# A change to a kernel

A Trainium2 kernel in raw Bass. Each change is traced through the code before it is run; then its result is given, and at the end why.

## The inputs

From the reference program:

~~~python
D_MODEL = 1024
BATCH = 1
SEQ = 256
DEPTH = 1
HEAD_DIM = 64
Q_BLOCK = 128
EPS = 1e-6
NEG = -1e30
FORCE_SCORE = 1e4
SB_HEADS = 8
SB_W = SB_HEADS * HEAD_DIM
NSA_HEADS = 8
NSA_GROUPS = 2
NSA_HPG = NSA_HEADS // NSA_GROUPS
NSA_W = NSA_HEADS * HEAD_DIM
NSA_KV_W = NSA_GROUPS * HEAD_DIM
CMP_LEN = 32
CMP_STRIDE = 16
SEL_BLOCK = 64
SEL_TOPN = 4
WINDOW = 256
HGRN_HEADS = 4
HGRN_DK = 128
HGRN_DV = 128
HGRN_K_W = HGRN_HEADS * HGRN_DK
HGRN_V_W = HGRN_HEADS * HGRN_DV
HGRN_CHUNK = 64
N_BRANCH = 3
IN_SPLITS = (SB_W, SB_W, SB_W, NSA_W, 6 * NSA_KV_W, 3 * NSA_HEADS, HGRN_K_W, HGRN_K_W, HGRN_V_W, HGRN_V_W, N_BRANCH * D_MODEL)
IN_WIDTH = sum(IN_SPLITS)
PEER_HEADS = 8
PEER_NKEYS = 128
PEER_EXPERTS = PEER_NKEYS * PEER_NKEYS
PEER_TOPK = 16
PEER_QDIM = 128
PEER_TOK_CHUNK = 128
DEPTH_2 = 2
N_A_LAYERS = DEPTH_2 // 2
N_B_LAYERS = DEPTH_2 - N_A_LAYERS
D_FF = 256 * ((8 * D_MODEL // 3 + 255) // 256)
CONV_WIDTH = 3
N_HEADS = D_MODEL // (2 * HEAD_DIM)
def setup_inputs(seed=0):
    out = dict(first_inputs(seed))
    for name, value in second_inputs(seed + 1).items():
        if name != "x":
            out[name + "_2"] = value
    return out
def setup_inputs(seed=0):
    import zlib
    import numpy as np
    out = dict(_drawn_inputs(seed))
    spreads = {}
    factors = {'norm_mix': 3.025,
     'norm_ffn': 15.169,
     'hgrn_norm': 6.316,
     'g_kv_2': 3.285,
     'g_subln_2': 50.901,
     'nsa_cmp_pe': 5.588}
    for name, (base, spread) in spreads.items():
        noise = np.random.default_rng([zlib.crc32(name.encode()), seed]).standard_normal(out[name].shape)
        drawn = base * np.exp(spread * noise) if base else spread * noise
        out[name] = jnp.asarray(drawn.astype(out[name].dtype))
    for name, factor in factors.items():
        out[name] = (out[name] * factor).astype(out[name].dtype)
    return out
~~~

## The kernel

This version passes the check below. Parts that the changes do not touch are left out, as marked.

~~~python
from contextlib import ExitStack
import concourse.bass as bass
import concourse.mybir as mybir
import numpy as np
F32, F32R = mybir.dt.float32, mybir.dt.float32r
U32 = mybir.dt.uint32
ALU = mybir.AluOpType
ACT = mybir.ActivationFunctionType
AX = mybir.AxisListType
P = 128
T, D = 256, 1024
TT = T // P
KD = D // P
HD = 64
# ... lines 15 to 18 left out
PAIRS = SB_W // P
# ... lines 20 to 25 left out
HG_HEADS = 4
# ... lines 27 to 30 left out
PANEL = 2048
PC = 256
SLOTS = 3
PE_HEADS, PE_K, PE_KEYS = 8, 16, 128
GROUP = 4
GROUPS = PE_K // GROUP
ROW = 2 * D
DIAGS = 8
LAMBDA_INIT = 0.8 - 0.6 * float(np.exp(-0.3))
DIFF_HEADS = 8
# ... lines 41 to 43 left out
def plan_panels():
    plan = []
    def add(name, count, pieces=1, words=PANEL, banks=(0, 1), spare=0):
        for j in range(count):
            b = banks[j % len(banks)] if banks else None
            plan.append((name, pieces, words, b, (b is not None) + spare))
    add("sb", 6)
    add("nsa_q", 2, pieces=4)
    add("nsa_kv", 3)
    add("nsa_gate", 1, words=KD * N_GATES, banks=(1,))
    add("hg", 8, banks=(1,))
# ... lines 55 to 62 stand in the diff
            add(name, 2)
            add(name, 1, banks=())
        add(name, 1, banks=())
    ffn("ffn0")
# ... lines 67 to 79 left out
PLAN = plan_panels()
NP = len(PLAN)
FIRST = {}
for _p, _e in enumerate(PLAN):
    FIRST.setdefault(_e[0], _p)
BANK = [e[3] for e in PLAN]
WORDS = [e[2] for e in PLAN]
# ... lines 87 to 98 stand in the diff
GAIN = {n: KD * j for n, j in (("f0", 0), ("conv", 2), ("f1", 4), ("f2", 6), ("attn", 8), ("f3", 10))}
CMP_AT = KD * 12
GAIN.update(mix=P, peer=P + KD, kv=P + 2 * KD)
TAPS = P + 3 * KD
GAIN["diff"] = TAPS + CONV_W * KD
KEYS_AT = GAIN["diff"] + 1
assert CMP_AT + CMP_LEN == P
NORMS = [("mix", 2, 1 / D, 1.0), ("hg", 8, 1 / 128, 1.0), ("peer", 2, 1 / D, 1.0), ("final", 2, 1 / D, 1.0),
# ... lines 107 to 109 left out
         ("pa", 2, 1 / D, 1.0), ("f3", 2, 1 / D, 1.0), ("p3", 2, 1 / D, 0.5)]
NIDX = {n: k for k, (n, *_) in enumerate(NORMS)}
HEAD_NORMS = ("hg", "diff")
POSTS = [("p0", "conv"), ("pc", "f1"), ("p1", "kv"), ("p2", "attn"), ("pa", "f3"), ("p3", None)]
# ... lines 114 to 120 stand in the diff
SPREAD = ["hg", "peer", "final", "p0", "pc", "p1", "p2", "pa", "p3"]
X_AT = {n: TT * (2 + HALVES * k) for n, k in POST_AT.items()}
GAINS_AT = {n: TT * (1 + HALVES * k) for n, k in POST_AT.items()}
SUM_STEPS = [1 if n in ("pc", "pa") else 3 for n, _ in POSTS]
# ... lines 125 to 130 left out
def build(nc, io):
    ctx = ExitStack()
    with ctx:
        place = {}
        def sb(name, shape, dt=F32):
            place[name] = -(-nc.sbuf_base // 32) * 32
            return ctx.enter_context(nc.sbuf_tensor(name, shape, dt))
        def over(name, shape, at, skip=0, dt=F32):
            return nc.alloc_sbuf_tensor_at(name, shape, dt, offset=place[at] + skip)
        def sem(name):
            return ctx.enter_context(nc.semaphore(name))
        raw = [sb(f"raw{s}", [P, PANEL]) for s in range(SLOTS)]
        hi = [sb(f"hi{s}", [P, PANEL], F32R) for s in range(SLOTS)]
        lo = [sb(f"lo{s}", [P, PANEL], F32R) for s in range(SLOTS)]
        x = sb("x", [P, TT, D])
        xn = sb("xn", [P, TT, D])
        xh = sb("xh", [P, KD, T], F32R)
        xl = sb("xl", [P, KD, T], F32R)
        oh = sb("oh", [P, 3, PAIRS, T], F32R)
        ol = sb("ol", [P, 3, PAIRS, T], F32R)
        ah = sb("ah", [P, 2, T], F32R)
        al = sb("al", [P, 2, T], F32R)
        ident = sb("ident", [P, P])
        cols = sb("cols", [P, KEYS_AT + PE_KEYS])
        rowbuf = sb("rowbuf", [P, 3, P])
        gb = sb("gb", [P, D])
        minus_half = sb("minus_half", [P, 16])
        slopes = sb("slopes", [P, 8])
        ss = sb("ss", [P, len(NORMS), 16])
        rstd = sb("rstd", [P, len(NORMS), 16])
# ... lines 161 to 218 left out
        a_m = [xn[:, t, :].rearrange("p (l t) -> p l t", l=LEVELS) for t in range(TT)]
        m_t = carve(KD, T, at=mixer_base - CMP_LEN * HD)
        m_tmp = [carve(4, T, at=nsa_base + 4 * T * half) for half in range(2)]
        top[0] = 0
# ... lines 223 to 233 stand in the diff
        pe_s = carve(2, PE_KEYS)
        pe_cand = carve(PE_K, PE_K)
# ... lines 236 to 245 left out
        pe_q = arena[:, 0:PE_HEADS * T].rearrange("p (h t) -> p h t", h=PE_HEADS)
# ... lines 247 to 274 left out
        PS = ctx.enter_context(nc.psum_tensor("ps", [P, 4, 512], F32))
        ACC = ctx.enter_context(nc.psum_tensor("acc", [P, 4, 512], F32))
        def bank(b):
            return PS[:, b, :] if b < 4 else ACC[:, b - 4, :]
# ... lines 279 to 287 left out
        raw_ready = [sem(f"raw_ready{s}") for s in range(SLOTS)]
        spread_loaded = sem("spread_loaded")
        hi_done, lo_done = sem("hi_done"), sem("lo_done")
        panel_used = sem("panel_used")
        evacuated = sem("evacuated")
# ... lines 293 to 296 left out
        tile_turned, tile_hi, tile_lo = ([sem(f"tile_{w}{t}") for t in range(TT)] for w in ("turned", "hi", "lo"))
# ... lines 298 to 300 left out
        sumsq = [sem(f"sumsq{t}") for t in range(TT)]
        rstd_ready = [sem(f"rstd_ready{t}") for t in range(TT)]
        rows_ready = [sem(f"rows_ready{t}") for t in range(TT)]
        hg_sq, df_sq = sem("hg_sq"), sem("df_sq")
        rstd_step = sem("rstd_step")
        turned, turned_hi, turned_lo = sem("turned"), sem("turned_hi"), sem("turned_lo")
        x_updated = sem("x_updated")
        dve_step = sem("dve_step")
        gain_used = sem("gain_used")
# ... lines 310 to 322 left out
        h_scored, h_masked, h_cross, h_out, h_o_ready = sem("h_scored"), sem("h_masked"), sem("h_cross"), sem("h_out"), sem("h_o_ready")
        h_zero = sem("h_zero")
# ... lines 325 to 330 stand in the diff
        best_ready, exp_done, gelu_done, act_ready = sem("best_ready"), sem("exp_done"), sem("gelu_done"), sem("act_ready")
        ff_hi, ff_lo = sem("ff_hi"), sem("ff_lo")
# ... lines 333 to 337 left out
        def wait(eng, s, value):
            if not isinstance(value, int) or value > 0:
                eng.wait_ge(s, value)
# ... lines 341 to 353 left out
        def rows_1024(w, c, n=PC):
            return w[:, c:c + n].rearrange("(k p) n -> p k n", p=P)
        block = ctx.enter_context(nc.Block())
        @block.sync
        def _(sp):
            sp.dma_start(x[:, :, :], io["x"][0].rearrange("(t p) d -> p t d", p=P)).then_inc(x_loaded, 16)
            def load(p, src, m=0, i=0):
                wait(sp, lo_done, p + m * i - (SLOTS - 1))
                k = src.shape[1]
                sp.dma_start(raw[p % SLOTS][:, 0:k * src.shape[2]].rearrange("p (k n) -> p k n", k=k), src)\
                    .then_inc(raw_ready[p % SLOTS], 16)
# ... lines 365 to 369 left out
            for j in range(2):
                wait(sp, lo_done, p - (SLOTS - 1))
                dst = raw[p % SLOTS][:, :].rearrange("p (k q d) -> p k q d", k=KD, q=4)
                for q in range(4):
                    h = 2 * j + q // 2 + 4 * (q % 2)
                    sp.dma_start(dst[:, :, q, :], w_in_cols(C_NQ + h * HD, HD)).then_inc(raw_ready[p % SLOTS], 16)
# ... lines 376 to 385 left out
            for b, name in enumerate(("w_branch_sb", "w_branch_nsa", "w_branch_hgrn")):
# ... lines 387 to 389 left out
                for half in range(2):
                    wait(sp, lo_done, p - (SLOTS - 1))
                    dst = raw[p % SLOTS][:, :].rearrange("p (i n) -> p i n", i=PAIRS)
                    w = io[name][0, :, half * 512:(half + 1) * 512]
                    for a in range(2):
                        src = (w.rearrange("(a i d) n -> a d i n", a=2, d=HD) if b == 1 else
# ... lines 396 to 405 stand in the diff
                else:
                    sp.wait_ge(v_used, UNITS * PE_K)
                sp.dma_start(spare_raw.rearrange("p (k n) -> p k n", k=KD), src).then_inc(spare_ready, 16)
            def load_ffn(f, s, following):
                l, k = f // 2, f % 2
                gate, up, down = (io[f"w_ffn_{n}_2"][l, k] for n in ("gate", "up", "down"))
                p0 = FIRST[f"ffn{f}"]
                def down_rows(i):
# ... lines 414 to 419 stand in the diff
                with sp.Fori(1, FF_STEPS) as i:
                    load(p0 + 1, column(gate, i), 3, i - 1)
                    load(p0 + 2, column(up, i), 3, i - 1)
                    load(p0 + 3, down_rows(i - 1), 3, i - 1)
# ... lines 424 to 459 left out
        def _(pool):
# ... lines 461 to 473 left out
            def norm_tile(name, t):
                k = NIDX[name]
                _, w, scale, factor = NORMS[k]
                c = slice(t * w // TT, (t + 1) * w // TT)
                m, rs = ss[:, k, c], rstd[:, k, c]
                pool.wait_ge(*{"hg": (hg_sq, TT * HG_HEADS), "diff": (df_sq, TT * DIFF_HEADS)}.get(name, (sumsq[t], SUMS[name])))
                if name in HALVED:
                    g.tensor_scalar(m, m, ss[:, k, TT + t:TT + t + 1], BIAS[name], ALU.add, ALU.add).then_inc(rstd_step, 1)
                else:
                    g.tensor_scalar(m, m, scale / factor ** 2, EPS / factor ** 2, ALU.mult, ALU.add).then_inc(rstd_step, 1)
                rstd_steps[0] += 1
                pool.wait_ge(rstd_step, rstd_steps[0])
                g.tensor_tensor(rs, m, minus_half[:, c], ALU.pow).then_inc(rstd_ready[t], 1)
            def norm(name):
                for t in range(TT):
                    norm_tile(name, t)
# ... lines 490 to 520 left out
            g.dma_start(gb[:, 0:HG_W], io["hgrn_norm"].partition_broadcast(P).rearrange("p a n -> p (a n)")).then_inc(spread_loaded, 16)
# ... lines 522 to 533 left out
            for name, _ in POSTS[1:]:
                gain_free[name] = (gain_used, GAINS_AT[name])
            def load_gain(name):
                pool.wait_ge(*gain_free[name])
# ... lines 538 to 549 stand in the diff
                    g.tensor_copy(idx_now[:, own], pe_idx[:, bass.ds(n * PE_K + r * GROUP, GROUP)]).then_inc(idx_copied, 1)
                    pool.wait_ge(idx_copied, 2 * (GROUPS * n + r) + 1)
                    g.tensor_tensor(pool_carrier, minus_half[:, 0:1], minus_half[:, 0:1], ALU.mult).then_inc(idx_copied, 1)
# ... lines 553 to 560 left out
                norm_tile("f0", t)
# ... lines 562 to 593 left out
        def _(act):
            def split(p, m=0, i=0):
                s = p % SLOTS
                act.wait_ge(raw_ready[s], along(LANDED, p, m, i))
                wait(act, panel_used, p + m * i - (SLOTS - 1))
                nc.scalar.activation(hi[s][:, 0:WORDS[p]], raw[s][:, 0:WORDS[p]], ACT.Copy).then_inc(hi_done, 1)
            def evac(p, out, func=ACT.Copy, scale=1.0, in_=None, m=0, i=0):
                act.wait_ge(panel_used, p + m * i + 1)
                nc.scalar.activation(out, bank(BANK[p]) if in_ is None else in_, func, scale=scale).then_inc(evacuated, 1)
# ... lines 603 to 613 left out
            def norm_rows(name):
                k = NIDX[name]
                wait(act, turned, XBASE[name])
                nc.scalar.activation(xn[:, 0, :], x[:, 0, :], ACT.Square, accum_out=ss[:, k, 0:1]).then_inc(sumsq[0], 1)
                act.wait_ge(rstd_ready[1], k + 1)
                nc.scalar.activation(xn[:, 1, :], x[:, 1, :], ACT.Copy, scale=rstd[:, k, 1:2]).then_inc(rows_ready[1], 1)
            def turn(name, out, gain):
                for b in range((SEND[name] - SBASE[name]) // 2):
                    act.wait_ge(turned, XBASE[name] + b + 1)
                    src = (PS if name == "diff" else ACC)[:, b, :].rearrange("p (k t) -> p k t", k=2)
                    if gain is None:
                        nc.scalar.activation(out[:, 2 * b:2 * b + 2, :], src, ACT.Copy).then_inc(turned_hi, 2)
                        continue
                    for j in range(2):
                        c = GAIN[gain] + (2 * b + j if gain != "diff" else 0)
                        nc.scalar.activation(out[:, 2 * b + j, :], src[:, j, :], ACT.Copy, scale=cols[:, c:c + 1])\
                            .then_inc(turned_hi, 1)
# ... lines 631 to 765 left out
            def hg_head(i):
# ... lines 767 to 775 left out
                for t in range(TT):
                    wait(act, hg_sq, TT * i - 1 + t)
                    nc.scalar.activation(hg_dump[:, t, :], bank(2)[:, t * P:(t + 1) * P], ACT.Square,
                                         accum_out=ss[:, NIDX["hg"], i + t * HG_HEADS:i + t * HG_HEADS + 1]).then_inc(hg_sq, 1)
                nc.scalar.activation(hg_o[:, :, i * P:(i + 1) * P], bank(2)[:, 0:2 * P].rearrange("p (t v) -> p t v", t=TT), ACT.Copy).then_inc(h_o_ready, 1)
# ... lines 781 to 784 left out
            for p in range(m0 + 4, FIRST["w_out"]):
                split(p + 2)
                if BANK[p] is not None:
                    gate_evac(p)
                if p == m0 + 2 * MERGE_STEP - 1:
                    turn("hg", oh[:, 2, :, :], None)
# ... lines 791 to 817 stand in the diff
                    act.wait_ge(u_used, PE_K * n + GROUP * (r + 1))
                    nc.scalar.activation(pe_gelu[:, own], pe_h[:, own], ACT.Gelu).then_inc(gelu_done, 1)
                    act.wait_ge(act_ready, GROUPS * n + r + 1)
# ... lines 821 to 827 stand in the diff
                weights(n)
                best_exp(n + 2)
            weights(UNITS - 2)
            weights(UNITS - 1)
            def turn_tile(name, t, out=xh):
                for g, ks in enumerate(TILE_KS):
                    if name in TURN_AT:
                        act.wait_ge(tile_turned[t], TURN_AT[name] + g + 1)
                    else:
                        act.wait_ge(tile_lo[t], TILE_AT[name] - KD + ks[-1] + 1)
                    for k in ks:
                        c = GAIN[name] + k
                        nc.scalar.activation(out[:, k, t * P:(t + 1) * P], turned_tile(t, k), ACT.Copy, scale=cols[:, c:c + 1]).then_inc(tile_hi[t], 1)
            def split_spare(s):
                act.wait_ge(spare_ready, 16 * (s + 1))
                wait(act, spare_used, s)
                nc.scalar.activation(spare_hi, spare_raw, ACT.Copy).then_inc(spare_hi_done, 1)
# ... lines 845 to 919 left out
                turn_tile("f0", t)
# ... lines 921 to 923 left out
            turn_tile("conv", 1)
# ... lines 925 to 950 left out
            turn_tile("f1", 1)
            ffn(1, SPARE["kv"])
            post("p1", down_sums("p1", 1), out=kvh)
            turn_tile("kv", 1, kvh)
# ... lines 955 to 981 left out
            turn_tile("attn", 1)
# ... lines 983 to 1026 left out
            turn_tile("f3", 1)
# ... lines 1028 to 1030 left out
        def _(dve):
# ... lines 1032 to 1037 left out
            def split(p, m=0, i=0):
                s = p % SLOTS
                dve.wait_ge(hi_done, p + m * i + 1)
                v.tensor_tensor(lo[s][:, 0:WORDS[p]], raw[s][:, 0:WORDS[p]], hi[s][:, 0:WORDS[p]].bitcast(F32), ALU.subtract).then_inc(lo_done, 1)
            def square(rows, dump, out):
                return v.scalar_tensor_tensor(out=dump, in0=rows, scalar=1.0, in1=rows, op0=ALU.mult, op1=ALU.mult, accum_out=out)
            def norm_rows(name):
                k = NIDX[name]
                wait(dve, turned, XBASE[name])
                square(x[:, 1, :], xn[:, 1, :], ss[:, k, 1:2]).then_inc(sumsq[1], 1)
                dve.wait_ge(rstd_ready[0], k + 1)
                v.tensor_scalar(xn[:, 0, :], x[:, 0, :], rstd[:, k, 0:1], None, ALU.mult).then_inc(rows_ready[0], 1)
            def turn(name, out_hi, out_lo, gain):
                for b in range((SEND[name] - SBASE[name]) // 2):
                    dve.wait_ge(turned_hi, SBASE[name] + 2 * b + 2)
                    src = (PS if name == "diff" else ACC)[:, b, :].rearrange("p (k t) -> p k t", k=2)
                    for j in range(2):
                        c = GAIN[gain] + (2 * b + j if gain != "diff" else 0) if gain else 0
                        s = cols[:, c:c + 1] if gain else 1.0
                        v.scalar_tensor_tensor(out=out_lo[:, 2 * b + j, :], in0=src[:, j, :], scalar=s,
                                               in1=out_hi[:, 2 * b + j, :].bitcast(F32), op0=ALU.mult, op1=ALU.subtract).then_inc(turned_lo, 1)
# ... lines 1059 to 1107 left out
            def then(ins):
                NSA_LINKS[0] += 1
                ins.then_inc(n_chain, 1)
                dve.wait_ge(n_chain, NSA_LINKS[0])
# ... lines 1112 to 1191 left out
                def then(ins, n=1):
                    ins.then_inc(h_chain, 1)
                    done[0] += 1
# ... lines 1195 to 1235 left out
            heads = lambda w: w.rearrange("p t (h d) -> p (t h) d", d=P)
# ... lines 1237 to 1241 left out
            for t in range(TT):
                own = slice(t * HG_HEADS, (t + 1) * HG_HEADS)
# ... lines 1244 to 1249 left out
            def merged(u):
# ... lines 1251 to 1264 left out
                own = m_t[:, 4 * half:4 * half + 4, :]
# ... lines 1266 to 1269 left out
                if b:
                    dve.wait_ge(m_mul, u + 1)
                    v.tensor_tensor(own, own, m_tmp[half], ALU.add).then_inc(m_added, 1)
                else:
                    dve.wait_ge(m_mul, u + 1)
            for p in range(m0 + 4, FIRST["w_out"]):
                if p > m0 + 4:
                    split(p + 2)
                b, j = divmod(p - m0, MERGE_STEP)
                if j >= 4:
                    merged(2 * b + j - 4)
                if p == m0 + 2 * MERGE_STEP + 4:
# ... lines 1282 to 1304 stand in the diff
                done = [0]
                def then(ins):
                    done[0] += 1
                    ins.then_inc(pe_chain, 1)
                def sync():
                    dve.wait_ge(pe_chain, before + done[0])
# ... lines 1311 to 1326 left out
                    then(v.max_index(idx[a][:, 8:16], vals[a][:, 8:16], src[a]))
                sync()
# ... lines 1329 to 1335 stand in the diff
            def best_pairs(n):
                then, sync, done = best_links(n, 1)
                wait(dve, exp_done, n)
                then(v.tensor_copy(pe_tif, pe_ti))
                then(v.tensor_tensor(pe_cand, pe_tv[:, 0, :].unsqueeze(2).to_broadcast([P, PE_K, PE_K]),
                                     pe_tv[:, 1, :].unsqueeze(1).to_broadcast([P, PE_K, PE_K]), ALU.add))
                sync()
                top16(then, sync, [pe_cand.rearrange("p i j -> p (i j)")], [pe_best], [pe_pos])
                v.tensor_scalar(pe_nb, pe_best[:, 0:1], -1.0, None, ALU.mult).then_inc(best_ready, 1)
                assert done[0] == BEST_LINKS[1], done
            def best_index(n):
# ... lines 1347 to 1365 left out
            def best(n, t, h):
                best_keys(n, t, h)
                best_pairs(n)
                best_index(n)
# ... lines 1370 to 1374 left out
            def dots(n, t, r):
                for k in range(r * GROUP, (r + 1) * GROUP):
                    dve.wait_ge(row_landed[k], 16 * (n + 1))
                    v.scalar_tensor_tensor(out=rows[k][:, 0:D], in0=rows[k][:, 0:D], scalar=1.0, in1=xn[:, t, :], op0=ALU.mult, op1=ALU.mult,
                                           accum_out=pe_h[:, k:k + 1]).then_inc(u_used, 1)
            def weigh(n, r):
                own = slice(r * GROUP, (r + 1) * GROUP)
# ... lines 1382 to 1384 left out
                v.tensor_tensor(pe_act[:, own], pe_gate[:, own], pe_gelu[:, own], ALU.mult).then_inc(act_ready, 1)
            def unit(n, t, ahead=None):
# ... lines 1387 to 1396 left out
                if ahead:
                    best_index(n + 2)
# ... lines 1399 to 1414 stand in the diff
                unit(n, 1, (1, n + 2 - PE_HEADS))
            with dve.Fori(UNITS - 2, UNITS) as n:
                unit(n, 1)
            def turn_tile(name, t, out_hi=xh, out_lo=xl, groups=range(len(TILE_KS))):
                own = slice(t * P, (t + 1) * P)
                for g in groups:
                    ks = TILE_KS[g]
                    dve.wait_ge(tile_hi[t], TILE_AT[name] + ks[-1] + 1)
                    for k in ks:
                        c = GAIN[name] + k
                        v.scalar_tensor_tensor(out=out_lo[:, k, own], in0=turned_tile(t, k), scalar=cols[:, c:c + 1],
                                               in1=out_hi[:, k, own].bitcast(F32), op0=ALU.mult, op1=ALU.subtract).then_inc(tile_lo[t], 1)
            def split_spare(s):
                dve.wait_ge(spare_hi_done, s + 1)
                v.tensor_tensor(spare_lo, spare_raw, spare_hi.bitcast(F32), ALU.subtract).then_inc(spare_lo_done, 1)
            dve.wait_ge(spread_loaded, 16 * 3)
            for t in range(TT):
                dve.wait_ge(v_used, PE_K * PE_HEADS * (t + 1))
                v.tensor_tensor(x[:, t, :], x[:, t, :], ACC[:, 2 * t:2 * t + 2, :].rearrange("p b n -> p (b n)"), ALU.add).then_inc(x_updated, 1)
# ... lines 1434 to 1437 left out
                    turn_tile("f0", 0, groups=(0,))
# ... lines 1439 to 1445 left out
                    turn_tile("f0", 0, groups=(1,))
                dve.wait_ge(rstd_ready[t], k + 1)
                v.tensor_scalar(xn[:, t, :], x[:, t, :], rstd[:, k, t:t + 1], None, ALU.mult).then_inc(rows_ready[t], 1)
            turn_tile("f0", 0, groups=(2,))
            turn_tile("f0", 1)
# ... lines 1451 to 1491 left out
                    dve.wait_ge(*((turned, XEND["diff"]) if name == "pa" else (tile_turned[t], len(TILE_KS) * (POST_AT[name] + (name != "p3")))))
# ... lines 1493 to 1534 left out
                def then(ins, n=1):
                    done[0] += n
                    ins.then_inc(cv_chain, n)
                    dve.wait_ge(cv_chain, c + done[0])
# ... lines 1539 to 1590 left out
                def then(ins):
                    done[0] = done[0] + 1
                    ins.then_inc(df_chain, 1)
                    dve.wait_ge(df_chain, done[0])
# ... lines 1595 to 1629 left out
            heads = lambda w: w.rearrange("p t (h e) -> p (t h) e", e=P)
            dve.wait_ge(df_o_ready, DIFF_HEADS)
            for t in range(TT):
                own = slice(t * DIFF_HEADS, (t + 1) * DIFF_HEADS)
                o = heads(df_o)[:, own]
                dve.wait_ge(rstd_ready[t], k + 1)
                v.tensor_tensor(o, o, rstd[:, k, own].unsqueeze(2).to_broadcast([P, DIFF_HEADS, P]), ALU.mult).then_inc(rows_ready[t], 1)
# ... lines 1637 to 1643 left out
        def _(pe):
            def mm(out, l, r, first, last):
                return nc.tensor.matmul(out, l, r, start=first, stop=last)
            def begin(p, m=0, i=0):
                pe.wait_ge(lo_done, p + m * i + 1)
                if BANK[p] is not None:
                    wait(pe, evacuated, along(EVAC, p, m, i) - 1)
            def exact3(out, lh, ll, rh, rl, first, last):
                mm(out, lh, rh, first, False)
                mm(out, lh, rl, False, False)
                return mm(out, ll, rh, False, last)
# ... lines 1655 to 1660 stand in the diff
                wh, wl = views(p, kt)
                c = slice(f * P, (f + 1) * P)
                for k in range(kt):
                    if stream in SBASE:
                        pe.wait_ge(turned_lo, SBASE[stream] + k + 1)
                    elif stream:
                        for t in range(TT):
                            pe.wait_ge(tile_lo[t], TILE_AT[stream] + k + 1)
                    last = exact3(out, wh[:, k, c], wl[:, k, c], rh[:, k, :], rl[:, k, :], k == 0, k == kt - 1)
                return last
            def token_tile(p, t, out, c=slice(0, PC), lh=xh, ll=xl, ks=range(KD), stream=None):
                wh, wl = views(p, KD)
                r = slice(t * P, (t + 1) * P)
                for k in ks:
                    if stream in SBASE:
                        pe.wait_ge(turned_lo, SBASE[stream] + k + 1)
                    elif stream:
                        pe.wait_ge(tile_lo[t], TILE_AT[stream] + k + 1)
                    last = exact3(out, lh[:, k, r], ll[:, k, r], wh[:, k, c], wl[:, k, c], k == 0, k == KD - 1)
                return last
            def panel_a(p, m=0, i=0, stream=None, rh=xh, rl=xl):
                begin(p, m, i)
                for f in range(2):
                    last = feature_tile(p, f, bank(BANK[p])[:, f * T:(f + 1) * T], rh=rh, rl=rl, stream=None if f else stream)
                last.then_inc(panel_used, 1)
            def panel_b(p, m=0, i=0, n=PC, lh=xh, ll=xl):
                begin(p, m, i)
                for t in range(TT):
                    last = token_tile(p, t, bank(BANK[p])[:, t * n:(t + 1) * n], slice(0, n), lh=lh, ll=ll)
                last.then_inc(panel_used, 1)
            def turn(name, rows):
                if SBASE[name]:
                    pe.wait_ge(turned_lo, SBASE[name])
                for t in range(TT):
                    pe.wait_ge(rows_ready[t], ROWS_AT[name] + 1)
                    for b in range(XEND[name] - XBASE[name]):
                        for j in range(2):
                            c = (2 * b + j) * P
                            last = nc.tensor.transpose((PS if name == "diff" else ACC)[:, b, j * T + t * P:j * T + (t + 1) * P], rows[:, t, c:c + P], ident[:, :])
                        if t == TT - 1:
                            last.then_inc(turned, 1)
# ... lines 1702 to 1843 left out
            def hg_head(i):
# ... lines 1845 to 1862 left out
                mm(out, a_x, hg_i[:, 0, i * P:(i + 1) * P], False, True).then_inc(h_out, 1)
            for i in range(HG_HEADS):
                hg_head(i)
            def branch(p):
# ... lines 1867 to 1871 left out
                last.then_inc(panel_used, 1)
            for p in range(m0 + 4, FIRST["w_out"]):
                if BANK[p] is not None:
                    fill(p)
                else:
                    if p == m0 + 2 * MERGE_STEP + 4:
                        pe.wait_ge(turned_lo, SEND["hg"])
                    branch(p)
# ... lines 1880 to 1913 stand in the diff
                        pe.wait_ge(diag_ready, PE_K * n + k + 1)
                        pe.wait_ge(row_landed[k], 16 * (n + 1))
                        for half in range(2):
                            last = mm(ACC[:, 2 * t + half, :], diag[:, k % DIAGS, :], rows[k][:, D + half * 512:D + (half + 1) * 512],
# ... lines 1918 to 1924 left out
            def turn_tile(name, t):
                pe.wait_ge(rows_ready[t], ROWS_AT[name] + 1)
                if name in HALF_AT:
                    pe.wait_ge(gain_used, GAINS_AT[POSTS[HALF_AT[name]][0]] + HALVES * (t + 1))
# ... lines 1929 to 2059 left out
            turn_tile("attn", 0)
# ... lines 2061 to 2064 left out
            turn_tile("attn", 1)
# ... lines 2066 to 2107 left out
    arrays, io = {}, {}
# ... lines 2109 to 2112 left out
        io[name] = nc.dram_tensor(f"in_{name}", a.shape, mybir.dt.from_np(a.dtype), kind="ExternalInput").ap()
# ... lines 2114 to 2117 left out
~~~

## The check

Each version is built for the chip and then run in the instruction-level simulator with its race detector on. The run must end, and the outputs must be finite and agree with the reference within bounds. A version can fail by a data race, a semaphore race, a deadlock, NaN or inf, wrong values, a read of memory that it has not written, or a refusal by the build. The simulator fills memory that was never written with NaN and refuses most reads of bytes that still belong to an earlier tile.

## Change 1, to the kernel above

~~~diff
--- before.py
+++ after.py
@@ -55,8 +55,9 @@
     for _ in range(3):
         add("merge", 4, banks=(1, 0))
         add("branch", 2, pieces=2, banks=())
-    add("w_out", 4)
-    add("peer_q", 4)
+    add("w_out", 4, banks=())
+    add("peer_q", 3, banks=())
+    add("peer_q", 1, pieces=0, banks=())
     def ffn(name):
         add(name, 1, spare=1)
         for _ in range(1, FF_STEPS):
@@ -87,12 +88,12 @@
 LANDED = [16 * sum(PLAN[q][1] for q in range(p % SLOTS, p + 1, SLOTS)) for p in range(NP)]
 EVAC = [sum(e[4] for e in PLAN[:p]) for p in range(NP + 1)]
 SPARE = {n: k for k, n in enumerate(["ffn0", "conv_in", "ffn1", "kv", "ffn2", "q", "ffn3"])}
-XPOSE = [("mix", 4), ("hg", 2), ("peer", 4), ("diff", 4)]
+XPOSE = [("mix", 4), ("hg", 2), ("diff", 4)]
 XBASE = {n: sum(b for _, b in XPOSE[:k]) for k, (n, _) in enumerate(XPOSE)}
 XEND = {n: XBASE[n] + b for n, b in XPOSE}
 SBASE = {n: 2 * b for n, b in XBASE.items()}
 SEND = {n: 2 * b for n, b in XEND.items()}
-ROWS_AT = {n: k for k, n in enumerate(["mix", "hg", "peer", "f0", "conv", "f1", "kv", "attn", "diff", "f3"])}
+ROWS_AT = {n: k for k, n in enumerate(["mix", "hg", "f0", "conv", "f1", "kv", "attn", "diff", "f3"])}
 TILE_KS = ((0, 1), (2, 3, 4), (5, 6, 7))
 TURN_AT = {n: len(TILE_KS) * k for k, n in enumerate(["f0", "conv", "f1", "kv", "attn", "f3"])}
 TILE_AT = {n: KD * k for k, n in enumerate(["f0", "conv", "f1", "kv", "f2", "attn", "f3"])}
@@ -114,7 +115,7 @@
 POST_AT = {n: k for k, (n, _) in enumerate(POSTS)}
 HALF_AT = {after: k for k, (_, after) in enumerate(POSTS) if after}
 HALVES = 2
-HALVED = [n for pair in POSTS for n in pair if n]
+HALVED = ["peer"] + [n for pair in POSTS for n in pair if n]
 SUMS = {n: sum(0 if m in HEAD_NORMS else HALVES if m in HALVED else 1 for m, *_ in NORMS[:k + 1]) for k, (n, *_) in enumerate(NORMS)}
 SCALE = {n: scale / factor ** 2 for n, _, scale, factor in NORMS}
 BIAS = {n: EPS / factor ** 2 for n, _, _, factor in NORMS}
@@ -223,11 +224,14 @@
         late = [(FIRST["ffn0"] + j) % SLOTS for j in (1, 2)]
         home = [carve(ROW) for _ in range(6)]
         rows = [over(f"rows{j}", [P, ROW], "oh", 4 * ROW * j)[:, :] for j in range(3)]
-        rows += home[1:] + home[:1]
-        rows += [raw[s][:, :] for s in late]
+        rows += home[1:4]
         rows += [over(f"rows_{w}{s}", [P, ROW], f"{w}{s}")[:, :] for w in ("hi", "lo") for s in late]
-        rows.append(over("rows_xh", [P, ROW], "xh")[:, :])
-        EARLY = 2
+        rows += [over(f"rows_{w}", [P, ROW], w)[:, :] for w in ("xh", "xl")]
+        rows += [home[4], home[5], raw[late[0]][:, :], home[0]]
+        EARLY = 3
+        wo_hi, wo_lo = (over(f"wo_{w}", [P, PANEL], o, 0, F32R)[:, :] for w, o in (("hi", "oh"), ("lo", "ol")))
+        q_last = home[4]
+        xt = home[5].rearrange("p (k t) -> p k t", k=KD)
         assert len(rows) == PE_K and place["ol"] == place["oh"] + 4 * 3 * PAIRS * T and place["al"] == place["ah"] + 4 * 2 * T
         diag = over("diag", [P, DIAGS, P], "ah")[:, :, :]
         pe_sc = carve(2, PE_HEADS, PE_KEYS)
@@ -325,6 +329,9 @@
         m_added, m_mul = sem("m_added"), sem("m_mul")
         m_hi, m_lo = sem("m_hi"), sem("m_lo")
         pe_scored, pe_sc_ready = sem("pe_scored"), sem("pe_sc_ready")
+        out_summed, x_added = sem("out_summed"), sem("x_added")
+        q_rows, q_turned, xt_ready = sem("q_rows"), sem("q_turned"), sem("xt_ready")
+        q_last_ready, q_done, q_copied = sem("q_last_ready"), sem("q_done"), sem("q_copied")
         pe_chain, idx_ready, idx_copied = sem("pe_chain"), sem("idx_ready"), sem("idx_copied")
         row_landed = [sem(f"row_landed{k}") for k in range(PE_K)]
         u_used, v_used, diag_ready = sem("u_used"), sem("v_used"), sem("diag_ready")
@@ -396,10 +403,14 @@
                                w.rearrange("(i a d) n -> a d i n", a=2, d=HD))[a]
                         sp.dma_start(dst[a * HD:(a + 1) * HD], src).then_inc(raw_ready[p % SLOTS], 16)
                     p += 1
-            for name in ("w_out", "peer_w_q"):
-                for j in range(4):
-                    load(p, rows_1024(io[name][0], j * PC))
-                    p += 1
+            for j in range(4):
+                load(p, rows_1024(io["w_out"][0], j * PC))
+                p += 1
+            for j in range(3):
+                load(p, rows_1024(io["peer_w_q"][0], j * PC))
+                p += 1
+            sp.wait_ge(m_lo, 3)
+            sp.dma_start(q_last.rearrange("p (k n) -> p k n", k=KD), rows_1024(io["peer_w_q"][0], 3 * PC)).then_inc(q_last_ready, 16)
             def load_spare(s, src):
                 if s:
                     sp.wait_ge(spare_lo_done, s)
@@ -414,6 +425,8 @@
                     return down[bass.ds(i * PC, PC), :].rearrange("(f p) n -> p f n", p=P)
                 def column(w, i):
                     return w[:, bass.ds(i * PC, PC)].rearrange("(k p) n -> p k n", p=P)
+                if f == 0:
+                    sp.wait_ge(panel_used, p0 - (SLOTS - 1))
                 load(p0, column(gate, 0))
                 if f == 0:
                     load_spare(s, column(up, 0))
@@ -538,12 +551,15 @@
                 src = spread[name]
                 g.dma_start(gb[:, 0:src.shape[1]], src.partition_broadcast(P).rearrange("p a n -> p (a n)")).then_inc(spread_loaded, 16)
             load_gain("peer")
-            norm("peer")
+            norm_tile("peer", 0)
             def gather(n):
                 pool.wait_ge(idx_ready, n + 1)
                 for r in range(GROUPS):
+                    if isinstance(n, int) and r == 0:
+                        pool.wait_ge(panel_used, FIRST["peer_q"])
+                    if isinstance(n, int) and r == 1:
+                        norm_tile("peer", 1)
                     if isinstance(n, int) and r == EARLY:
-                        pool.wait_ge(pe_scored, PE_HEADS // 2 + 1)
                         pool.wait_ge(panel_used, FIRST["ffn0"])
                     wait(pool, v_used, PE_K * (n - 1) + GROUP * (r + 1))
                     own = slice(r * GROUP, (r + 1) * GROUP)
@@ -791,27 +807,53 @@
             for n, f in enumerate((slice(0, 4), slice(4, 6), slice(6, 8))):
                 act.wait_ge(m_added, 3 + n)
                 nc.scalar.activation(xh[:, f, :], m_t[:, f, :], ACT.Copy).then_inc(m_hi, 1)
-            for j in range(4):
-                split(FIRST["w_out"] + j + 2)
-            act.wait_ge(evacuated, EVAC[FIRST["peer_q"]])
-            norm_rows("peer")
-            turn("peer", xh, "peer")
+            split(FIRST["w_out"] + 2)
+            p = FIRST["w_out"] + 3
+            act.wait_ge(raw_ready[p % SLOTS], LANDED[p])
+            act.wait_ge(panel_used, FIRST["w_out"])
+            nc.scalar.activation(wo_hi, raw[p % SLOTS][:, :], ACT.Copy).then_inc(hi_done, 1 + 4)
+            def square_rows(t):
+                k = NIDX["peer"]
+                for b in range(HALVES):
+                    act.wait_ge(x_added, HALVES * t + b + 1)
+                    half = slice(b * 512, (b + 1) * 512)
+                    nc.scalar.activation(xn[:, t, half], x[:, t, half], ACT.Square, scale=SCALE["peer"] ** 0.5,
+                                         accum_out=ss[:, k, TT * b + t:TT * b + t + 1]).then_inc(sumsq[t], 1)
+            def rows_turned(t):
+                for g in range(2):
+                    act.wait_ge(q_turned, 2 * t + g + 1)
+                    nc.scalar.activation(xt[:, 4 * g:4 * g + 4, t * P:(t + 1) * P], bank((0 if t else 4) + g).rearrange("p (k t) -> p k t", k=4),
+                                         ACT.Copy).then_inc(xt_ready, 1)
+            def query(t, h):
+                n = PE_HEADS * t + h
+                act.wait_ge(q_done, n + 1)
+                nc.scalar.activation(pe_q[:, h, t * P:(t + 1) * P], bank(6 + n % 2)[:, 0:P], ACT.Copy).then_inc(q_copied, 1)
+            def scores(h):
+                act.wait_ge(pe_scored, h + 1)
+                nc.scalar.activation(pe_sc[:, :, h, :], bank(4 + h % 2)[:, 0:2 * P].rearrange("p (a k) -> p a k", a=2),
+                                     ACT.Copy).then_inc(pe_sc_ready, 1)
             def best_exp(n):
                 act.wait_ge(best_ready, n + 1)
                 nc.scalar.activation(pe_exp[:, bass.ds(n * PE_K, PE_K)], pe_best, ACT.Exp, bias=pe_nb,
                                      accum_out=pe_sum[:, bass.ds(n, 1)]).then_inc(exp_done, 1)
-            p0 = FIRST["peer_q"]
-            for j in range(4):
-                if j < 3:
-                    split(p0 + j + 2)
-                evac(p0 + j, pe_q[:, 2 * j:2 * j + 2, :].rearrange("p h t -> p (h t)"))
-                if j == 2:
-                    best_exp(0)
-                act.wait_ge(pe_scored, j + 1)
-                own = slice(j % 2 * 2 * P, (j % 2 + 1) * 2 * P)
-                for a in range(2):
-                    nc.scalar.activation(pe_sc[:, a, 2 * j:2 * j + 2, :].rearrange("p h k -> p (h k)"), ACC[:, 2 * a + j // 2, own],
-                                         ACT.Copy).then_inc(pe_sc_ready, 1)
+            square_rows(0)
+            rows_turned(0)
+            query(0, 0)
+            best_exp(0)
+            query(0, 1)
+            query(0, 2)
+            scores(1)
+            square_rows(1)
+            for h in range(3, PE_HEADS):
+                query(0, h)
+                scores(h - 1)
+            rows_turned(1)
+            scores(PE_HEADS - 1)
+            for h in range(PE_HEADS):
+                query(1, h)
+                if h == 3:
+                    best_exp(1)
+            split(FIRST["ffn0"])
             def weights(n):
                 for r in range(GROUPS):
                     own = slice(r * GROUP, (r + 1) * GROUP)
@@ -821,7 +863,6 @@
                     for k in range(r * GROUP, (r + 1) * GROUP):
                         wait(act, v_used, PE_K * n + k + 1 - DIAGS)
                         nc.scalar.activation(diag[:, k % DIAGS, :], ident[:, :], ACT.Copy, scale=pe_act[:, k:k + 1]).then_inc(diag_ready, 1)
-            best_exp(1)
             weights(0)
             best_exp(2)
             with act.Fori(1, UNITS - 2) as n:
@@ -1282,23 +1323,28 @@
                     merged_low(slice(0, 4), 1)
                 if p == m0 + 2 * MERGE_STEP - 1:
                     turn("hg", oh[:, 2, :, :], ol[:, 2, :, :], None)
-            for j in range(4):
-                p = FIRST["w_out"] + j
-                split(p + 2)
-                dve.wait_ge(panel_used, p + 1)
-                xc = x[:, :, j * PC:(j + 1) * PC]
-                v.tensor_tensor(xc, xc, bank(BANK[p]).rearrange("p (t n) -> p t n", t=TT), ALU.add).then_inc(evacuated, 1)
-            dve.wait_ge(evacuated, EVAC[FIRST["peer_q"]])
-            norm_rows("peer")
-            turn("peer", xh, xl, "peer")
-            dve.wait_ge(turned, XEND["peer"])
+            split(FIRST["w_out"] + 2)
+            p = FIRST["w_out"] + 3
+            dve.wait_ge(hi_done, p + 1)
+            v.tensor_tensor(wo_lo, raw[p % SLOTS][:, :], wo_hi.bitcast(F32), ALU.subtract).then_inc(lo_done, 1 + 4)
+            def add_output(t):
+                for b in range(HALVES):
+                    if t:
+                        dve.wait_ge(panel_used, FIRST["w_out"] + 2 * (b + 1))
+                    else:
+                        dve.wait_ge(out_summed, b + 1)
+                    xc = x[:, t, b * 512:(b + 1) * 512]
+                    v.tensor_tensor(xc, xc, bank(2 * t + b), ALU.add).then_inc(x_added, 1)
+            def scale_rows(t):
+                dve.wait_ge(x_added, HALVES * (t + 1))
+                dve.wait_ge(rstd_ready[t], NIDX["peer"] + 1)
+                for b in range(HALVES):
+                    half = slice(b * 512, (b + 1) * 512)
+                    v.scalar_tensor_tensor(out=xn[:, t, half], in0=x[:, t, half], scalar=rstd[:, NIDX["peer"], t:t + 1], in1=gb[:, half],
+                                           op0=ALU.mult, op1=ALU.mult).then_inc(gain_used if b else q_rows, 1)
+            add_output(0)
             dve.wait_ge(spread_loaded, 16 * 2)
-            for t in range(TT):
-                dve.wait_ge(rows_ready[t], ROWS_AT["peer"] + 1)
-                v.tensor_tensor(xn[:, t, :], xn[:, t, :], gb[:, :], ALU.mult).then_inc(gain_used, 1)
-            dve.wait_ge(gain_used, TT)
-            p0 = FIRST["peer_q"]
-            split(p0 + 2)
+            scale_rows(0)
             BEST_LINKS = (17, 13, 14)
             def best_links(n, part):
                 before = sum(BEST_LINKS) * n + sum(BEST_LINKS[:part])
@@ -1329,7 +1375,10 @@
             def best_keys(n, t, h):
                 then, sync, done = best_links(n, 0)
                 scores = PS[:, :, :].rearrange("p (a g) (h k) -> p a (g h) k", a=2, h=PE_HEADS // 2) if t else pe_sc
-                then(v.tensor_copy(pe_s, scores[:, :, bass.ds(h, 1), :].rearrange("p a h k -> p a (h k)")))
+                own = scores[:, :, bass.ds(h, 1), :].rearrange("p a h k -> p a (h k)")
+                if isinstance(n, int) and n == 0:
+                    own = bank(0)[:, 0:2 * PE_KEYS].rearrange("p (a k) -> p a k", a=2)
+                then(v.tensor_copy(pe_s, own))
                 sync()
                 top16(then, sync, [pe_s[:, a, :] for a in range(2)], [pe_tv[:, a, :] for a in range(2)], [pe_ti[:, a, :] for a in range(2)])
                 assert done[0] == BEST_LINKS[0], done
@@ -1399,16 +1448,23 @@
                 weigh(n, 2)
                 dots(n, t, 3)
                 weigh(n, 3)
+            dve.wait_ge(pe_scored, 1)
+            best(0, 0, 0)
+            add_output(1)
+            dve.wait_ge(pe_sc_ready, 1)
+            best_keys(1, 0, 1)
+            scale_rows(1)
+            best_pairs(1)
+            best_index(1)
             dve.wait_ge(pe_sc_ready, 2)
-            best(0, 0, 0)
-            split(p0 + 3)
-            best(1, 0, 1)
-            dve.wait_ge(pe_sc_ready, PE_HEADS)
+            dve.wait_ge(gain_used, TT)
+            dve.wait_ge(q_rows, TT)
             unit(0, 0, (0, 2))
-            split(p0 + 4)
+            split(FIRST["ffn0"])
+            dve.wait_ge(pe_sc_ready, PE_HEADS - 1)
             with dve.Fori(1, PE_HEADS - 2) as n:
                 unit(n, 0, (0, n + 2))
-            dve.wait_ge(pe_scored, PE_HEADS // 2 + 1)
+            dve.wait_ge(panel_used, FIRST["ffn0"])
             with dve.Fori(PE_HEADS - 2, PE_HEADS) as n:
                 unit(n, 0, (1, n + 2 - PE_HEADS))
             with dve.Fori(PE_HEADS, UNITS - 2) as n:
@@ -1655,6 +1711,8 @@
             def views(p, kt):
                 if p is None:
                     return [w.rearrange("p (k n) -> p k n", k=kt) for w in (spare_hi, spare_lo)]
+                if p == FIRST["w_out"] + 3:
+                    return [w.rearrange("p (k n) -> p k n", k=kt) for w in (wo_hi, wo_lo)]
                 s = p % SLOTS
                 return [w[s][:, :WORDS[p]].rearrange("p (k n) -> p k n", k=kt) for w in (hi, lo)]
             def feature_tile(p, f, out, kt=KD, rh=xh, rl=xl, stream=None):
@@ -1880,34 +1938,83 @@
                 if p == m0 + 2 * MERGE_STEP - 1:
                     pe.wait_ge(m_mul, 3)
                     turn("hg", hg_o)
-            p = FIRST["w_out"]
-            begin(p)
-            for n, ks in enumerate((range(0, 4), range(4, 6), range(6, 8))):
-                pe.wait_ge(m_lo, n + 1)
-                token_tile(p, 0, bank(BANK[p])[:, 0:PC], ks=ks)
-            token_tile(p, 1, bank(BANK[p])[:, PC:2 * PC]).then_inc(panel_used, 1)
-            for j in range(1, 4):
-                panel_b(p + j)
-            turn("peer", xn)
-            def peer_scores(out, t, heads):
-                for h in heads:
-                    for a in range(2):
-                        r = slice(a * HD, (a + 1) * HD)
-                        last = mm(out[:, 2 * a + h // 4, (h % 4) * P:(h % 4 + 1) * P], pe_q[r, h, t * P:(t + 1) * P], cols[r, KEYS_AT:KEYS_AT + PE_KEYS], True, True)
-                last.then_inc(pe_scored, 1)
-            def first_scores(j):
-                pe.wait_ge(evacuated, EVAC[FIRST["peer_q"]] + j + 1)
-                wait(pe, pe_sc_ready, 2 * j)
-                peer_scores(ACC, 0, (2 * j, 2 * j + 1))
+            w0, q0 = FIRST["w_out"], FIRST["peer_q"]
+            def out_tile(j, t, ks=range(KD)):
+                return token_tile(w0 + j, t, bank(2 * t + j // 2)[:, j % 2 * PC:(j % 2 + 1) * PC], ks=ks)
+            def turn_rows(t, g):
+                if g:
+                    pe.wait_ge(gain_used, t + 1)
+                else:
+                    pe.wait_ge(q_rows, t + 1)
+                for k in range(4):
+                    c = slice((4 * g + k) * P, (4 * g + k + 1) * P)
+                    last = nc.tensor.transpose(bank((0 if t else 4) + g)[:, k * P:(k + 1) * P], xn[:, t, c], ident[:, :])
+                last.then_inc(q_turned, 1)
+            def query(t, h):
+                n = PE_HEADS * t + h
+                j, f = divmod(h, 2)
+                if j < 3:
+                    pe.wait_ge(raw_ready[(q0 + j) % SLOTS], LANDED[q0 + j])
+                else:
+                    pe.wait_ge(q_last_ready, 16)
+                w = (raw[(q0 + j) % SLOTS][:, :] if j < 3 else q_last).rearrange("p (k n) -> p k n", k=KD)
+                wait(pe, q_copied, n - 1)
+                for k in range(KD):
+                    if k % 4 == 0:
+                        pe.wait_ge(xt_ready, 2 * t + k // 4 + 1)
+                    last = mm(bank(6 + n % 2)[:, 0:P], w[:, k, f * P:(f + 1) * P], xt[:, k, t * P:(t + 1) * P], k == 0, k == KD - 1)
+                last.then_inc(q_done, 1)
+            def scores(t, h, out):
+                pe.wait_ge(q_copied, PE_HEADS * t + h + 1)
+                for a in range(2):
+                    r = slice(a * HD, (a + 1) * HD)
+                    last = mm(out[a], pe_q[r, h, t * P:(t + 1) * P], cols[r, KEYS_AT:KEYS_AT + PE_KEYS], True, True)
+                return last
+            def first_scores(h):
+                b = bank(4 + h % 2 if h else 0)
+                wait(pe, pe_sc_ready, h - 2)
+                scores(0, h, [b[:, a * P:(a + 1) * P] for a in range(2)]).then_inc(pe_scored, 1)
+            def later_scores(h):
+                last = scores(1, h, [PS[:, 2 * a + h // 4, h % 4 * P:(h % 4 + 1) * P] for a in range(2)])
+                if h % 2:
+                    last.then_inc(panel_used, 1)
+            pe.wait_ge(evacuated, EVAC[w0])
             for j in range(4):
-                panel_a(FIRST["peer_q"] + j, stream=None if j else "peer")
+                begin(w0 + j)
                 if j == 0:
-                    first_scores(0)
-                if j > 1:
-                    first_scores(j - 1)
-            first_scores(3)
-            peer_scores(PS, 1, range(PE_HEADS))
-            pe.wait_ge(pe_sc_ready, PE_HEADS)
+                    for n, ks in enumerate((range(0, 4), range(4, 6), range(6, 8))):
+                        pe.wait_ge(m_lo, n + 1)
+                        out_tile(j, 0, ks)
+                else:
+                    last = out_tile(j, 0)
+                    if j % 2:
+                        last.then_inc(out_summed, 1)
+            out_tile(0, 1).then_inc(panel_used, 1)
+            turn_rows(0, 0)
+            out_tile(1, 1, range(0, 2))
+            turn_rows(0, 1)
+            out_tile(1, 1, range(2, 4))
+            pe.wait_ge(x_added, HALVES)
+            query(0, 0)
+            out_tile(1, 1, range(4, 6))
+            first_scores(0)
+            out_tile(1, 1, range(6, 8)).then_inc(panel_used, 1)
+            out_tile(2, 1).then_inc(panel_used, 1)
+            out_tile(3, 1).then_inc(panel_used, 1)
+            query(0, 1)
+            for h in range(2, PE_HEADS):
+                query(0, h)
+                first_scores(h - 1)
+            pe.wait_ge(pe_chain, 1)
+            for g in range(2):
+                turn_rows(1, g)
+            first_scores(PE_HEADS - 1)
+            query(1, 0)
+            for h in range(1, PE_HEADS):
+                query(1, h)
+                later_scores(h - 1)
+            later_scores(PE_HEADS - 1)
+            pe.wait_ge(pe_sc_ready, PE_HEADS - 1)
             for t in range(TT):
                 def expert_sums(n, first=False, final=False):
                     for k in range(PE_K):
~~~

### Trace

1. The hunks, in order, with W = FIRST["w_out"], Q = W+4 and FIRST["ffn0"] = W+8.
 - Plan: w_out and peer_q lose their banks, and the last peer_q panel has 0 pieces.
 - "peer" leaves XPOSE and ROWS_AT and joins HALVED.
 - `rows` is reordered. EARLY becomes 3. wo_hi, wo_lo, q_last and xt are overlays.
 - Eight semaphores are added.
 - Sync: three query loads, q_last behind `m_lo` 3, and a `panel_used` wait before ffn0.
 - Pool: norm_tile("peer", 1) moves into gather.
 - ACT: half squares, wo_hi, xt, query and score copies.
 - DVE: wo_lo, add_output, scale_rows, and best(0) taken from bank 0.
 - PE: per-tile outputs, transposes, fp32 queries and scores.

2. Do the +5 increments break the counts? ACT has split up to W+1 in the loop and then does W+2, so hi_done is W+3 and then W+8. DVE waits W+4 for wo_lo, and lo_done goes from W+3 to W+8. PE begin(W+3) waits lo_done W+4, which only the jump meets. split(ffn0) brings hi_done to W+9, and DVE waits exactly W+9. Both semaphores have one incrementing engine. The counts agree.

3. Are the raw slots free for the query loads? Load W+4 waits lo_done W+2 (slot of W+1), W+5 waits W+3, and W+6 waits W+4, reached after wo_lo has read raw of W+3. ffn0 uses slot (W+8)%3, which holds query panel 1. `sp.wait_ge(panel_used, p0 - (SLOTS - 1))` is W+6. panel_used is W+4 after out_tile(3,1), W+5 after later_scores(1), and W+6 after later_scores(3), behind query(1,3), the last use of panel 1. The next ffn panels come after load_spare, whose first call waits for all of v_used. This closes.

4. wo_hi covers oh and wo_lo covers ol, 8 KiB inside 12 KiB each. `act.wait_ge(panel_used, FIRST["w_out"])` puts the write after the last branch read, and wo_lo follows through hi_done. Row count is 3+3+4+2+4 = 16. Groups 0 to 2 are oh/ol, home[1:4], late hi/lo, xh and xl. All are dead once panel_used reaches Q, which gather(0) waits for. Group 3 is home[4] (q_last), home[5] (xt), raw[late[0]] (W%3, query panel 2) and home[0] (pe_q). It waits panel_used W+8, after the final score matmul. raw[late[1]] is no longer a row, so query panel 0 is safe.

5. Could the q_last DMA meet a reader of old arena bytes? m_lo 3 follows m_hi, m_added and m_mul, so the merge tensors have been read. The head rows were transposed and turned before branch 2. The exact carve offsets are left out. pe_q and xt writes come later still.

6. PSUM, tile 0: j=0,1 fill bank 0 and j=2,3 bank 1. Groups in one bank run one after another, so a later start clears bits only, not the finished half; the Trainium skill's page on PSUM says data stays. out_summed 1 and 2 gate the adds. Tile 1 fills banks 2 and 3; add_output(1) waits W+2 and W+4. out_tile(1,1) is cut into four k ranges, but start is only at k=0 and the interleaved work uses banks 5, 6 and 0. Its open group in bank 2 is untouched.

7. Bank 0: first_scores(0) comes after `pe.wait_ge(x_added, HALVES)`. DVE copies it with the first pe_chain link, and turn_rows(1,0) waits pe_chain 1. ACT reads banks 0 and 1 into xt; query(1,0) waits xt_ready 4 before later_scores(0) writes bank 0. Banks 2 and 3 were read before q_rows 2, which PE has waited for.

8. Banks 4 and 5: transposes of tile 0 are drained by xt_ready 2. first_scores(3) reuses bank 5 with pe_sc_ready 1 (h=1 copied), h=4 reuses bank 4 with 2 (h=2), and h=7 waits 5 (h=5). Banks 6 and 7: query n waits q_copied n-1, so copy n-2 is finished; n=15 waits 14. Expert sums wait pe_sc_ready 7 and q_copied 16. No pair is left open.

9. Norm: SUMS is mix 1, hg 1, peer 3. ACT puts halves in columns t and 2+t, scaled by SCALE**0.5 before squaring. norm_tile adds the two plus BIAS, the same mean. rstd_ready waits 3. The rows get x*rstd*gb, and the transposed rows already carry the gain. rows_ready for f0 drops to 3, matching the removed peer increments; turned for diff starts at 6. gain_used still rises by two.

10. Does the engine order form a cycle? DVE best(0) needs first_scores(0), which needs ACT query(0,0), already ahead of ACT's best_exp(0). DVE add_output(1) needs W+4, which PE reaches alone. best_keys(1) needs ACT scores(1), before ACT square_rows(1). ACT square_rows(1) needs x_added 4, issued before best_keys(1). scale_rows(1) needs Pool's second norm, after group 0 of gather(0), which needs idx_ready 1 and W+4. PE turn_rows(1) needs scale_rows(1). ACT rows_turned(1) follows query(0,7), which PE issued earlier. ACT best_exp(1) needs best_pairs(1), which needs exp_done 1, long posted. No cycle appears.

11. Could group 3 of gather(0) hold everything? It needs W+8, hence ACT's query(1,7), hence best_exp(1), hence best_pairs(1), none of which needs rows. ACT split(ffn0) needs W+6 only. DVE unit(0) then proceeds, and its head 2 scores are covered by pe_sc_ready 2. Heads 3 to 7 follow at 7. Tile 1 scores follow panel_used W+8.

12. Is norm_tile("peer", 1) run once? `isinstance(n, int)` does it for every integer gather, and load_gain("final") must not precede gather(0). Those calls are in left-out lines; no printed line shows a second integer call or that placement.

13. Legality: queries use fp32 raw, q_last and xt, the same type as the existing score matmul. Outputs are 128 columns in one bank. DVE operands have at most one PSUM tensor. The gb first-half read signals only q_rows, but PE waits q_rows 2 before it raises panel_used to W+8, which Pool waits for inside gather(0). Fp32 products keep the precision that the three-product form aimed at.

14. No printed line yields a fault. The riskiest access is the group 3 gather over q_last, xt, panel 2 and pe_q, closed by `pool.wait_ge(panel_used, FIRST["ffn0"])`. What remains is the unseen Pool call order and the arena offsets. The forecast is that the check is met.

Verdict before the run: it passes the check (chance of passing: 77 in 100).

### Result

The version failed with a data race.

~~~text
PsumBankConflict: PSUM bank conflict (core 0): PE WRITE(ps) and the earlier PE WRITE(ps) both use PSUM bank 0, partitions 0-31, and nothing orders them: the earlier instruction is PE instruction #2497 and engine PE is only synchronized with PE instructions through #2490. PSUM collision: two Tensor Engine matmuls from different row tiles (stationary operands at SBUF partitions 0 and 64, tiling mode 64x128) write the same PSUM bank quadrant (partitions 0-127 and 0-127) without ordering. The PE array runs different row tiles of one tiling mode concurrently; on trn2 this is NRT error 1004 (PSUM_COLLISION) at 4 or more fp32 columns per matmul and silently wrong sums at 1-2 columns.
Prior Instruction I-8197 :  PE Matmult wait:S[q_copied]>=1 out=[dt.float32@ps_set:[[2048, 128], [1, 128]]] in=[dt.float32@cols_set+177:[[305, 64], [1, 128]], dt.float32@arena_set:[[16968, 64], [1, 128]]] start_tensor_calc=True stop_tensor_calc=True tile_size=(64, 128) tile_position=(0, 0) 
Current Instruction I-8198 :  PE Matmult out=[dt.float32@ps_set+128:[[2048, 128], [1, 128]]] in=[dt.float32@cols_set+19697:[[305, 64], [1, 128]], dt.float32@arena_set+1085952:[[16968, 64], [1, 128]]] start_tensor_calc=True stop_tensor_calc=True tile_size=(64, 128) tile_position=(64, 0)  update:S[pe_scored]++1
~~~

## Trying a fix

I-8197 and I-8198 are the two matmuls of `first_scores(0)`: the first waits `q_copied` 1 and uses stationary partitions 0-63; the second starts at element 64*305+177 = 19697, hence row tile 64, and bumps `pe_scored`. Change 1's `b[:, a * P:(a + 1) * P]` puts both in bank 0, columns 0 and 128. Disjoint columns do not help: row tiles run concurrently. Heads 1 to 7 repeat the slip in bank 4 or 5; `later_scores` is sound through `2 * a + h // 4`. The repair must keep one row tile per bank. Head 0 can use banks 0 and 1, both freed by `x_added` 2. Later heads can use 4 and 5 together, so head h must then wait for copy h-1. Both copies must read the new layout.

~~~diff
--- before.py
+++ after.py
@@ -831,6 +831,5 @@
             def scores(h):
                 act.wait_ge(pe_scored, h + 1)
-                nc.scalar.activation(pe_sc[:, :, h, :], bank(4 + h % 2)[:, 0:2 * P].rearrange("p (a k) -> p a k", a=2),
-                                     ACT.Copy).then_inc(pe_sc_ready, 1)
+                nc.scalar.activation(pe_sc[:, :, h, :], ACC[:, 0:2, 0:P], ACT.Copy).then_inc(pe_sc_ready, 1)
             def best_exp(n):
                 act.wait_ge(best_ready, n + 1)
@@ -1378,5 +1377,5 @@
                 own = scores[:, :, bass.ds(h, 1), :].rearrange("p a h k -> p a (h k)")
                 if isinstance(n, int) and n == 0:
-                    own = bank(0)[:, 0:2 * PE_KEYS].rearrange("p (a k) -> p a k", a=2)
+                    own = PS[:, 0:2, 0:PE_KEYS]
                 then(v.tensor_copy(pe_s, own))
                 sync()
@@ -1972,7 +1971,6 @@
                 return last
             def first_scores(h):
-                b = bank(4 + h % 2 if h else 0)
-                wait(pe, pe_sc_ready, h - 2)
-                scores(0, h, [b[:, a * P:(a + 1) * P] for a in range(2)]).then_inc(pe_scored, 1)
+                wait(pe, pe_sc_ready, h - 1)
+                scores(0, h, [bank((4 if h else 0) + a)[:, 0:P] for a in range(2)]).then_inc(pe_scored, 1)
             def later_scores(h):
                 last = scores(1, h, [PS[:, 2 * a + h // 4, h % 4 * P:(h % 4 + 1) * P] for a in range(2)])
~~~

Each row tile now has its own bank. The tighter wait closes no cycle: ACT issues `scores(h - 1)` before it needs `first_scores(h)`, and `scores(6)` precedes `rows_turned(1)`. Tile 0's transposes left banks 4 and 5 by `xt_ready` 2; `pe_chain` 1 covers DVE's read of banks 0 and 1 before `turn_rows(1, g)`. No space or count changes. The remaining risk is a later fault that the early stop hid, such as an arena overlap or the unseen Pool order. Chance of passing: 77 in 100.

The patched version passed the check.

The run confirms the cure in the simulator; the patched version was not run on a chip. The patch gives up the alternation of banks 4 and 5: head h's scores now wait for head h-1's copy. "The repair must keep one row tile per bank" is too strong, since a wait between the two matmuls would also order them. "No space or count changes" is false of the wait, which went from `h - 2` to `h - 1`.

## Why change 1 failed

The deciding rule is in the message and on the Trainium skill's PSUM page: two TensorE writes from different row tiles may not be in one bank × quadrant at the same time. Before the change, `peer_scores` wrote `out[:, 2 * a + h // 4, ...]`, so the two halves lay two banks apart. A chip would be harmed: that page records error 1004 for such writes at 4 or more fp32 columns, and these have 128. This kernel on a chip: not run.

The trace in hindsight. Steps 7 and 8 asked only whether a bank had been drained before reuse, never whether the two writes within one call could overlap. Step 8 ended "No pair is left open", although the pair inside each `first_scores` call was open. Step 13 cleared the queries as "the same type as the existing score matmul" and "128 columns in one bank", without noting the start partition from `r` or that the removed `peer_scores` kept a=0 and a=1 in different banks. Setting `b[:, a * P:(a + 1) * P]` beside `r = slice(a * HD, (a + 1) * HD)` would have shown it.

Step 14's "No printed line yields a fault" is false for the same reason, and it named the group 3 gather as the riskiest access instead. Step 10's "which PE reaches alone" is false: before `out_tile(3, 1)` PE waits for DVE's `x_added`, `q_rows` and `gain_used` and for ACT's `xt_ready` and `q_copied`. Those increments come from work that DVE and ACT issue before `add_output(1)` and `square_rows(1)`, so no cycle follows. Step 10 left one pair unlisted: PE issues `turn_rows(1, g)` after `query(0, 7)` and before `first_scores(7)`, so ACT's `scores(PE_HEADS - 1)` rightly follows `rows_turned(1)`. Its conclusion of no cycle is not contradicted by the run of the patched version.

To carry over. When a change moves the outputs of matmuls with fewer than 128 contraction rows, list each one's operand start partition and PSUM bank. Two from different row tiles of one tiling mode with nothing ordering them must not share a bank quadrant, even at disjoint columns.
